# Sharing the S5 input normalisation between the Vector engine and GpSimd, with the reciprocal RMS handed over through SBUF

A Trainium2 kernel in raw Bass, reviewed for correctness before it was run.

## The reference

~~~python
import math
import jax, jax.numpy as jnp
from jax import lax
import numpy as np
D_MODEL = 1024
BATCH = 1
SEQ = 512
DEPTH = 2
DEC_BATCH = 8
DEC_SEQ = 8
PAST_LEN = 4096
PAGE_SIZE = 128
N_MIXERS = 2
N_MLSTM = (DEPTH + 1) // 2
N_S5 = DEPTH // 2
M_HEADS = 8
QK_DIM = D_MODEL // 2
V_DIM = D_MODEL
DK = QK_DIM // M_HEADS
DV = V_DIM // M_HEADS
MLSTM_CHUNK = 64
IN_COLS = 2 * QK_DIM + 2 * V_DIM + 2 * M_HEADS
S5_GROUP = 16
S5_GROUPS = D_MODEL // S5_GROUP
S5_STATE = 64
DT_MIN = 0.001
DT_MAX = 0.1
D_FF = 4 * D_MODEL
EPS = 1e-6
kernel_name = "mlstm_s5_hybrid_decode_step"
def rms_norm(x, g):
    xf = x.astype(jnp.float32)
    y = xf * lax.rsqrt(jnp.mean(xf * xf, axis=-1, keepdims=True) + EPS)
    return (y * g.astype(jnp.float32)).astype(x.dtype)
def sq_relu_mlp(x, w_up, w_down):
    h = jnp.square(jax.nn.relu(jnp.einsum('bld,df->blf', x, w_up)))
    return jnp.einsum('blf,fd->bld', h, w_down)
def mlstm_chunkwise(q, k, v, logi, logf, C0, n0, m0):
    B, L = q.shape[0], q.shape[1]
    cs = math.gcd(L, MLSTM_CHUNK)
    nc = L // cs
    def to_chunks(a):
        a = a.reshape((B, nc, cs) + a.shape[2:])
        return jnp.swapaxes(jnp.moveaxis(a, 1, 0), 2, 3)
    mask = jnp.tril(jnp.ones((cs, cs), dtype=bool))
    def step(carry, xs):
        C, n, m = carry
        qc, kc, vc, li, lf = xs
        b = jnp.cumsum(lf, axis=-1)
        logD = b[..., :, None] - b[..., None, :] + li[..., None, :]
        logD = jnp.where(mask, logD, -jnp.inf)
        inter = b + m[..., None]
        m_t = jnp.maximum(inter, jnp.max(logD, axis=-1))
        w_intra = jnp.exp(logD - m_t[..., None])
        w_inter = jnp.exp(inter - m_t)
        s = jnp.einsum('bhtd,bhsd->bhts', qc, kc) * w_intra
        num = (w_inter[..., None] * jnp.einsum('bhtd,bhde->bhte', qc, C)
               + jnp.einsum('bhts,bhse->bhte', s, vc))
        den = w_inter * jnp.einsum('bhtd,bhd->bht', qc, n) + jnp.sum(s, axis=-1)
        den = jnp.maximum(jnp.abs(den), jnp.exp(-m_t))
        h = num / den[..., None]
        m_new = m_t[..., -1]
        decay = jnp.exp(b[..., -1] + m - m_new)
        ws = jnp.exp(b[..., -1:] - b + li - m_new[..., None])
        C_new = decay[..., None, None] * C + jnp.einsum('bhs,bhsd,bhse->bhde', ws, kc, vc)
        n_new = decay[..., None] * n + jnp.einsum('bhs,bhsd->bhd', ws, kc)
        return (C_new, n_new, m_new), h
    xs = (to_chunks(q), to_chunks(k), to_chunks(v), to_chunks(logi), to_chunks(logf))
    (C, n, m), h = lax.scan(step, (C0, n0, m0), xs)
    h = jnp.moveaxis(jnp.swapaxes(h, 2, 3), 0, 1).reshape(B, L, M_HEADS, DV)
    return h, C, n, m
def mlstm_mixer(x, w_in, b_i, b_f, head_g, w_out, C0, n0, m0):
    B, L, _ = x.shape
    f32 = jnp.float32
    proj = jnp.einsum('bld,de->ble', x, w_in).astype(f32)
    q, k, v, o, gi, gf = jnp.split(
        proj, [QK_DIM, 2 * QK_DIM, 2 * QK_DIM + V_DIM, 2 * QK_DIM + 2 * V_DIM,
               2 * QK_DIM + 2 * V_DIM + M_HEADS], axis=-1)
    q = q.reshape(B, L, M_HEADS, DK)
    k = k.reshape(B, L, M_HEADS, DK) * (DK ** -0.5)
    v = v.reshape(B, L, M_HEADS, DV)
    logi = gi + b_i.astype(f32)
    logf = jax.nn.log_sigmoid(gf + b_f.astype(f32))
    h, C, n, m = mlstm_chunkwise(q, k, v, logi, logf,
                                 C0.astype(f32), n0.astype(f32), m0.astype(f32))
    h = h * lax.rsqrt(jnp.mean(h * h, axis=-1, keepdims=True) + EPS)
    h = h.reshape(B, L, V_DIM) * head_g.astype(f32) * jax.nn.sigmoid(o)
    out = jnp.einsum('ble,ed->bld', h.astype(x.dtype), w_out)
    return out, C, n, m
def s5_mixer(x, lam_re, lam_im, log_dt, b_re, b_im, c_re, c_im, d_skip, w_glu, h0_re, h0_im):
    B, L, _ = x.shape
    f32 = jnp.float32
    u = x.astype(f32).reshape(B, L, S5_GROUPS, S5_GROUP)
    dt = jnp.exp(log_dt.astype(f32))[:, None]
    lr, li = lam_re.astype(f32), lam_im.astype(f32)
    mag = jnp.exp(lr * dt)
    a_re, a_im = mag * jnp.cos(li * dt), mag * jnp.sin(li * dt)
    den = lr * lr + li * li
    z_re = a_re - 1.0
    coef_re = (z_re * lr + a_im * li) / den
    coef_im = (a_im * lr - z_re * li) / den
    br, bi = b_re.astype(f32), b_im.astype(f32)
    bb_re = coef_re[..., None] * br - coef_im[..., None] * bi
    bb_im = coef_re[..., None] * bi + coef_im[..., None] * br
    bu_re = jnp.einsum('blgc,gpc->blgp', u, bb_re)
    bu_im = jnp.einsum('blgc,gpc->blgp', u, bb_im)
    a_re_s = jnp.broadcast_to(a_re[None, None], (1, L, S5_GROUPS, S5_STATE))
    a_im_s = jnp.broadcast_to(a_im[None, None], (1, L, S5_GROUPS, S5_STATE))
    def combine(e1, e2):
        a1r, a1i, b1r, b1i = e1
        a2r, a2i, b2r, b2i = e2
        return (a1r * a2r - a1i * a2i, a1r * a2i + a1i * a2r,
                a2r * b1r - a2i * b1i + b2r, a2r * b1i + a2i * b1r + b2i)
    acr, aci, bcr, bci = lax.associative_scan(combine, (a_re_s, a_im_s, bu_re, bu_im), axis=1)
    h0r = h0_re.astype(f32)[:, None]
    h0i = h0_im.astype(f32)[:, None]
    h_re = acr * h0r - aci * h0i + bcr
    h_im = acr * h0i + aci * h0r + bci
    y = (jnp.einsum('gcp,blgp->blgc', c_re.astype(f32), h_re)
         - jnp.einsum('gcp,blgp->blgc', c_im.astype(f32), h_im)
         + d_skip.astype(f32).reshape(S5_GROUPS, S5_GROUP) * u)
    y = jax.nn.gelu(y.reshape(B, L, D_MODEL)).astype(x.dtype)
    ag = jnp.einsum('bld,de->ble', y, w_glu)
    a, g = jnp.split(ag, 2, axis=-1)
    out = a * jax.nn.sigmoid(g)
    return out, h_re[:, -1], h_im[:, -1]
def trunk(x, mC, mn, mm, sre, sim, p):
    new_C, new_n, new_m, new_re, new_im = [], [], [], [], []
    for layer in range(DEPTH):
        j = layer // N_MIXERS
        h = rms_norm(x, p['norm_mix_g'][layer])
        if layer % N_MIXERS == 0:
            out, C, n, m = mlstm_mixer(h, p['mlstm_w_in'][j], p['mlstm_b_i'][j], p['mlstm_b_f'][j],
                                       p['mlstm_head_norm_g'][j], p['mlstm_w_out'][j],
                                       mC[j], mn[j], mm[j])
            new_C.append(C)
            new_n.append(n)
            new_m.append(m)
        else:
            out, hr, hi = s5_mixer(h, p['s5_lambda_re'][j], p['s5_lambda_im'][j], p['s5_log_dt'][j],
                                   p['s5_b_re'][j], p['s5_b_im'][j], p['s5_c_re'][j], p['s5_c_im'][j],
                                   p['s5_d'][j], p['s5_w_glu'][j], sre[j], sim[j])
            new_re.append(hr)
            new_im.append(hi)
        x = x + out.astype(x.dtype)
        x = x + sq_relu_mlp(rms_norm(x, p['norm_ffn_g'][layer]),
                            p['ffn_w_up'][layer], p['ffn_w_down'][layer]).astype(x.dtype)
    y = rms_norm(x, p['norm_final_g'])
    return (y, jnp.stack(new_C), jnp.stack(new_n), jnp.stack(new_m),
            jnp.stack(new_re), jnp.stack(new_im))
def setup_inputs(seed: int = 0) -> dict:
    key = jax.random.key(seed)
    ks = jax.random.split(key, 32)
    f32 = jnp.float32
    nrm = lambda k, shape, s: jax.random.normal(k, shape, f32) * s
    lam_re = -0.5 + nrm(ks[0], (N_S5, S5_GROUPS, S5_STATE), 0.01)
    lam_im = (math.pi * jnp.arange(S5_STATE, dtype=f32))[None, None] + nrm(ks[1], (N_S5, S5_GROUPS, S5_STATE), 0.01)
    log_dt = jax.random.uniform(ks[2], (N_S5, S5_GROUPS), f32, math.log(DT_MIN), math.log(DT_MAX))
    b_f = jnp.linspace(3.0, 6.0, M_HEADS, dtype=f32)[None] + nrm(ks[3], (N_MLSTM, M_HEADS), 0.1)
    return {
        'x_prompt': nrm(ks[4], (BATCH, SEQ, D_MODEL), 1.0),
        'x_sample': nrm(ks[5], (DEC_BATCH, DEC_SEQ, D_MODEL), 1.0),
        'state_mlstm_C': nrm(ks[6], (N_MLSTM, DEC_BATCH, M_HEADS, DK, DV), 0.5),
        'state_mlstm_n': nrm(ks[7], (N_MLSTM, DEC_BATCH, M_HEADS, DK), 0.5),
        'state_mlstm_m': nrm(ks[8], (N_MLSTM, DEC_BATCH, M_HEADS), 0.5),
        'state_s5_re': nrm(ks[9], (N_S5, DEC_BATCH, S5_GROUPS, S5_STATE), 0.3),
        'state_s5_im': nrm(ks[10], (N_S5, DEC_BATCH, S5_GROUPS, S5_STATE), 0.3),
        'norm_mix_g': 1.0 + nrm(ks[11], (DEPTH, D_MODEL), 0.02),
        'norm_ffn_g': 1.0 + nrm(ks[12], (DEPTH, D_MODEL), 0.02),
        'norm_final_g': 1.0 + nrm(ks[13], (D_MODEL,), 0.02),
        'mlstm_w_in': nrm(ks[14], (N_MLSTM, D_MODEL, IN_COLS), D_MODEL ** -0.5),
        'mlstm_b_i': -1.0 + nrm(ks[15], (N_MLSTM, M_HEADS), 0.1),
        'mlstm_b_f': b_f,
        'mlstm_head_norm_g': 1.0 + nrm(ks[16], (N_MLSTM, V_DIM), 0.02),
        'mlstm_w_out': nrm(ks[17], (N_MLSTM, V_DIM, D_MODEL), V_DIM ** -0.5),
        's5_lambda_re': lam_re,
        's5_lambda_im': lam_im,
        's5_log_dt': log_dt,
        's5_b_re': nrm(ks[18], (N_S5, S5_GROUPS, S5_STATE, S5_GROUP), (2 * S5_GROUP) ** -0.5),
        's5_b_im': nrm(ks[19], (N_S5, S5_GROUPS, S5_STATE, S5_GROUP), (2 * S5_GROUP) ** -0.5),
        's5_c_re': nrm(ks[20], (N_S5, S5_GROUPS, S5_GROUP, S5_STATE), S5_STATE ** -0.5),
        's5_c_im': nrm(ks[21], (N_S5, S5_GROUPS, S5_GROUP, S5_STATE), S5_STATE ** -0.5),
        's5_d': nrm(ks[22], (N_S5, D_MODEL), 1.0),
        's5_w_glu': nrm(ks[23], (N_S5, D_MODEL, 2 * D_MODEL), D_MODEL ** -0.5),
        'ffn_w_up': nrm(ks[24], (DEPTH, D_MODEL, D_FF), D_MODEL ** -0.5),
        'ffn_w_down': nrm(ks[25], (DEPTH, D_FF, D_MODEL), D_FF ** -0.5),
    }
def reference(x_prompt, x_sample, state_mlstm_C, state_mlstm_n, state_mlstm_m, state_s5_re, state_s5_im,
              norm_mix_g, norm_ffn_g, norm_final_g, mlstm_w_in, mlstm_b_i, mlstm_b_f, mlstm_head_norm_g,
              mlstm_w_out, s5_lambda_re, s5_lambda_im, s5_log_dt, s5_b_re, s5_b_im, s5_c_re, s5_c_im,
              s5_d, s5_w_glu, ffn_w_up, ffn_w_down):
    params = dict(norm_mix_g=norm_mix_g, norm_ffn_g=norm_ffn_g, norm_final_g=norm_final_g,
                  mlstm_w_in=mlstm_w_in, mlstm_b_i=mlstm_b_i, mlstm_b_f=mlstm_b_f,
                  mlstm_head_norm_g=mlstm_head_norm_g, mlstm_w_out=mlstm_w_out,
                  s5_lambda_re=s5_lambda_re, s5_lambda_im=s5_lambda_im, s5_log_dt=s5_log_dt,
                  s5_b_re=s5_b_re, s5_b_im=s5_b_im, s5_c_re=s5_c_re, s5_c_im=s5_c_im,
                  s5_d=s5_d, s5_w_glu=s5_w_glu, ffn_w_up=ffn_w_up, ffn_w_down=ffn_w_down)
    f32 = jnp.float32
    bp = x_prompt.shape[0]
    z_C = jnp.zeros((N_MLSTM, bp, M_HEADS, DK, DV), f32)
    z_n = jnp.zeros((N_MLSTM, bp, M_HEADS, DK), f32)
    z_m = jnp.zeros((N_MLSTM, bp, M_HEADS), f32)
    z_s = jnp.zeros((N_S5, bp, S5_GROUPS, S5_STATE), f32)
    y_prompt, p_C, p_n, p_m, p_re, p_im = trunk(x_prompt, z_C, z_n, z_m, z_s, z_s, params)
    y_sample, s_C, s_n, s_m, s_re, s_im = trunk(x_sample, state_mlstm_C, state_mlstm_n, state_mlstm_m,
                                                state_s5_re, state_s5_im, params)
    return (y_prompt, y_sample, p_C, p_n, p_m, p_re, p_im, s_C, s_n, s_m, s_re, s_im)
_drawn_inputs = setup_inputs
def setup_inputs(seed=0):
    import zlib
    import numpy as np
    out = dict(_drawn_inputs(seed))
    spreads = {}
    factors = {'norm_final_g': 20.376,
     'mlstm_head_norm_g': 14.775,
     's5_lambda_re': 53.981,
     'norm_ffn_g': 4.716,
     's5_c_re': 8.0,
     's5_c_im': 8.0,
     's5_d': 4.923,
     's5_w_glu': 4.305}
    for name, (base, spread) in spreads.items():
        noise = np.random.default_rng([zlib.crc32(name.encode()), seed]).standard_normal(out[name].shape)
        drawn = base * np.exp(spread * noise) if base else spread * noise
        out[name] = __import__('jax').numpy.asarray(drawn.astype(out[name].dtype))
    for name, factor in factors.items():
        out[name] = (out[name] * factor).astype(out[name].dtype)
    return out
~~~

## The kernel before

This version passed the check below.

Parts that the change does not touch are left out, as marked.

~~~python
from contextlib import ExitStack
import numpy as np
import concourse.bass as bass
from concourse import mybir
ALU = mybir.AluOpType
ACT = mybir.ActivationFunctionType
F32 = mybir.dt.float32
F32R = mybir.dt.float32r
P = 128
D = 1024
KT = D // P
B = 8
T = 8
TS = B * T
L = 512
N = TS + L
HN = N // 2
COLS = N // T
NB = L // P
H = 8
DK = 64
DV = 128
E1 = DV + 1
GATE_ROW = 96 + 16
FF = 4
G = 64
GC = 16
SP = 64
GP = G // 2
EPS = 1e-6
PAD = (T - 1) * GC
TAPS = PAD + T * GC
TWO_PI_HI = 6.28125
TWO_PI_LO = 0.0019353071795864769
MAGIC = 12582912.0
I_QKVO = 1
I_OUT = 25
I_FFN = (33, 97)
I_GLU = 81
HID0 = (8, 56)
N_SLABS = 129
SLABS_F = 8
PAIRS_F = 4
SPLITS = 4
PRODUCTS = 7
UP = (33, 41, 97, 105, 113, 121)
PLAIN = (49, 65)
BEHIND = (41, 49, 105, 113, 121)
# ... lines 49 to 73 left out
def build(nc, x_prompt, x_sample, st_C, st_n, st_m, st_re, st_im, g_mix, g_ffn, g_fin, w_in, b_i, b_f,
          g_head, w_out, lam_re, lam_im, log_dt, b_re, b_im, c_re, c_im, s5_d, w_glu, w_up, w_down,
          y_prompt, y_sample, p_C, p_n, p_m, p_re, p_im, s_C, s_n, s_m, s_re, s_im):
    d_taps = nc.dram_tensor("d_taps", (D, TAPS), F32, kind="Internal").ap()
    d_ub = nc.dram_tensor("d_ub", (H, L), F32, kind="Internal").ap()
    d_u = nc.dram_tensor("d_u", (T, GC, G, COLS), F32, kind="Internal").ap()
    d_y = nc.dram_tensor("d_y", (D, T, COLS), F32, kind="Internal").ap()
# ... lines 81 to 86 left out
    with ctx:
        def sb(name, shape, dt=F32, stack=None):
            return (stack or ctx).enter_context(nc.sbuf_tensor(name, shape, dt))
# ... lines 90 to 93 left out
        R = sb("R", [P, N])
# ... lines 95 to 125 left out
        with ExitStack() as mixer:
# ... lines 127 to 133 left out
            OT = sb("OT", [P, 5, E1], stack=mixer)
# ... lines 135 to 138 left out
            CP = sb("CP", [DK, 2, DV], stack=mixer)
            TK = sb("TK", [P, 5, P], stack=mixer)
            EX = sb("EX", [P, 5, 96], stack=mixer)
            SEL = sb("SEL", [8, H, P], stack=mixer)
            Msk = sb("Msk", [TS, TS], stack=mixer)
            MB = sb("MB", [TS, B], stack=mixer)
# ... lines 145 to 152 left out
        with ExitStack() as s5_mem:
            EC = sb("EC", [P, GP, SP], stack=s5_mem)
            ES = sb("ES", [P, GP, SP], stack=s5_mem)
            bb = sb("bb", [P, 2, GP, GC], stack=s5_mem)
            PW = sb("PW", [P, 3, T + 1, GP], stack=s5_mem)
            CA = sb("CA", [P, 2, GP, T + 1, GC], stack=s5_mem)
            CT = CA[:].rearrange("p r g j c -> p (r g j c)")
# ... lines 160 to 171 left out
            with ExitStack() as buf_mem:
                buf_mem.enter_context(nc.sbuf_tensor("rbuf_tbuf", [P, 2, N], F32))
                hB = sb("hB", [P, 8, HN], stack=buf_mem)
            rowsel = ptmp[:, 0, 0:11 * GC]
            with ExitStack() as s5_run:
                GS = sb("GS", [P, 2, 4, T * GC], stack=s5_run)
                gtmp = sb("gtmp", [P, 4, T * GC], stack=s5_run)
                rot = sb("rot", [P, 2, 4, SP], stack=s5_run)
                rho = sb("rho", [P, 2, 4, SP], stack=s5_run)
                Hst = sb("Hst", [P, 2, 2, 4, COLS + 1], stack=s5_run)
                hP = sb("hP", [P, 2, GP], stack=s5_run)
                R2 = sb("R2", [P, COLS], stack=s5_run)
            with ExitStack() as glu_mem:
                gbuf = sb("gbuf", [P, N], stack=glu_mem)
# ... lines 186 to 188 left out
        E = qkvo[:, 16 - KT:16, :].rearrange("p a n -> p (a n)")[:, 0:4032].rearrange("p (s n) -> p s n", s=3)
# ... lines 190 to 195 left out
        with ExitStack() as s5_a:
            U2 = sb("U2", [P, G, COLS], stack=s5_a)
            with ExitStack() as un_mem:
                unat = sb("unat", [P, 6, N], stack=un_mem)
                GT0 = sb("GT0", [P, 8, P], stack=un_mem)
        GT = (GT0[:], unat[:, 2:4].rearrange("p a n -> p (a n)")[:, 0:8 * P].rearrange("p (g m) -> p g m", g=8))
        hN = unat[:, 4, 0:2 * B * GP].rearrange("p (r b g) -> p r b g", r=2, b=B)
        yv = [acc[:], sqb[:]] + [U2[:, 8 * k:8 * k + 8, :].rearrange("p g b -> p (g b)") for k in range(6)]
        taps_pair = [late[:, j // 2, 4 * (j % 2):4 * (j % 2) + 4].rearrange("p a n -> p (a n)")[:, 0:16 * P]
                     .rearrange("p (g m) -> p g m", g=16) for j in range(4)]
# ... lines 206 to 214 left out
        ps = ctx.enter_context(nc.psum_tensor("ps", [P, 8, 512], F32))
        XB = (0, 2, 4, 6, 2, 4, 6, 2)
# ... lines 217 to 245 left out
        def sems(names):
            return [ctx.enter_context(nc.semaphore(n)) for n in names.split()]
# ... lines 248 to 273 left out
        (bb_done, pool_pre, taps_done, kt_act, taps_set, taps_out, h0_act) = sems(
            "bb_done pool_pre taps_done kt_act taps_set taps_out h0_act")
        (u_ready, y7_out, row_sel, r2_pe, r2_act, r2_ready, un_ready) = sems(
            "u_ready y7_out row_sel r2_pe r2_act r2_ready un_ready")
        (s5_set, gs_ready, gt_done, gt_ready, v_done, h_ready, cols_ready, hst_ready, sy_done, yev_ready) = sems(
            "s5_set gs_ready gt_done gt_ready v_done h_ready cols_ready hst_ready sy_done yev_ready")
# ... lines 280 to 285 left out
        blk_in, ub_in, raw_in, ps_free, c_in, c_out, y2_out = (
            [ctx.enter_context(nc.semaphore(f"{n}{s}")) for s in range(2)]
            for n in ("blk_in", "ub_in", "raw_in", "ps_free", "c_in", "c_out", "y2_out"))
        u2_in = [ctx.enter_context(nc.semaphore(f"u2_in{j}")) for j in range(4)]
        mt_in = [ctx.enter_context(nc.semaphore(f"mt_in{j}")) for j in range(4)]
        u_out = yn_in = [ctx.enter_context(nc.semaphore(f"u_out_yn_in{k}")) for k in range(KT)]
# ... lines 292 to 349 left out
        X_SLABS = {1: (I_OUT, 1), 2: (I_FFN[0] + 40, 1), 3: (I_GLU + 1, 2)}
# ... lines 351 to 355 left out
                base += step * q
                eng.wait_ge(ps_free[base % 2], base // 2 + 1 + step * j)
        def prep_hi(act, q, j, stage, n, v):
            wait_x(act, stage, q, j)
            k = q + 2 * j
            nc.scalar.activation(tile(xg_hi, k), tile(x, k), ACT.Identity,
                                 scale=gain(v, k)).then_inc(xhi_done, 1)
        def prep_lo(dve, k, n, v):
            dve.wait_ge(xhi_done, KT * n + 1 + k)
            nc.vector.scalar_tensor_tensor(tile(xg_lo, k), tile(x, k), gain(v, k), tile(xg_hi, k).bitcast(F32),
                                           ALU.mult, ALU.subtract).then_inc(xg_ready, 1)
        ACC0 = (0, 0, 8, 15, 23, 28)
        def square_sums(pool, stage):
            n0 = ACC0[stage]
            wait_x(pool, stage, 0)
            nc.gpsimd.tensor_tensor(acc[:], x[:, 0], x[:, 0], ALU.mult).then_inc(acc_done, 1)
            for k in range(1, ACC0[stage + 1] - n0):
                pool.wait_ge(acc_done, n0 + k)
                wait_x(pool, stage, k)
                nc.gpsimd.tensor_tensor(sqb[:], x[:, k], x[:, k], ALU.mult).then_inc(sq_done, 1)
                pool.wait_ge(sq_done, n0 - (stage - 1) + k)
                nc.gpsimd.tensor_tensor(acc[:], acc[:], sqb[:], ALU.add).then_inc(acc_done, 1)
        def last_squares(dve, stage):
            wait_x(dve, stage, KT - 1)
            nc.vector.tensor_tensor(R[:], x[:, KT - 1], x[:, KT - 1], ALU.mult).then_inc(sq7_done, 1)
        GB = (6, 6, 2, 2, 2, 2, 2, 2)
        A2 = ps[:, 0].rearrange("p (r q c) -> p r q c", r=2, q=4)
        R2P = ps[:, 1, 0:COLS]
        Y_TILES = {6: (0, 1), 7: (2, 3), 8: (4, 5, 6, 7)}
        Y_GROUPS = ((0, 1), (2, 3), (4, 5), (6,), (7,))
        YB = (0, 2, 6, 0, 2)
        FILL = {0: 16, 6: 10, 7: 10}
        OFF = [0, 512, 1024, 896]
        block = ctx.enter_context(nc.Block())
        @block.sync
        def _(sp):
            sp.dma_start(vrow[0:2 * KT, :], g_mix.rearrange("v (k p) -> (v k) p", p=P)).then_inc(x_in, 16)
            for hf, arrived in enumerate((x_in, x2_in)):
                c = slice(hf * D // 2, (hf + 1) * D // 2)
                sp.dma_start(xtok[:, 1:5, c], x_prompt[0].rearrange("(i p) d -> p i d", p=P)[:, :, c]).then_inc(arrived, 16)
                sp.dma_start(xtok[0:TS, 0, c], x_sample.rearrange("b t d -> (b t) d")[:, c]).then_inc(arrived, 16)
                load_slab(sp, hf, 0, slab_in[:, :, 24 * P + 16 - P:24 * P + 16] if hf == 0 else slab_in[:, :, 0:P])
            for b4 in range(4):
                for b2 in range(2):
                    sp.dma_start(nrow[b4 * 8:b4 * 8 + 8, b2 * DK:(b2 + 1) * DK],
                                 st_n[0, 2 * b4 + b2]).then_inc(nrow_in, 16)
            with nc.allow_non_contiguous_dma(reason="80 numbers"):
                sp.dma_start(gs[:, M0:M0 + B], st_m[0].rearrange("b h -> h b")).then_inc(gate_in, 16)
                sp.dma_start(gs[:, BI:BI + 1], b_i.rearrange("a h -> h a")).then_inc(gate_in, 16)
                sp.dma_start(gs[:, BF:BF + 1], b_f.rearrange("a h -> h a")).then_inc(gate_in, 16)
            for ri, a in enumerate((c_re, c_im)):
                for dup in range(2):
                    sp.dma_start(craw[:, ri, :, dup, :],
                                 a[0].rearrange("(k g) c p -> (g c) k p", g=8)).then_inc(craw_in, 16)
            load_slab(sp, 2, 0, slab_in[:, :, P:2 * P])
            load_slab(sp, 3, 0, slab_in[:, :, 2 * P:3 * P])
            with sp.Fori(0, 10) as j:
                for q in range(2):
                    load_slab(sp, 4 + q, j, slab_in[:, :, bass.ds((3 + q) * P + j * (2 * P), P)])
            sp.wait_ge(m_ready, 1)
            sp.dma_start(d_ub, qkvo[0:8, 24, TS:N]).then_inc(ub_out, 16)
            def load_u_row(h):
                if h < 2:
                    sp.wait_ge(ub_out, 16)
                else:
                    sp.wait_ge(exp_done, h - 1)
                sp.dma_start(Ub[h % 2], d_ub[h:h + 1, :].to_broadcast([P, L])).then_inc(ub_in[h % 2], 16)
            load_slab(sp, 24, 0, slab_in[:, :, 23 * P:24 * P])
            load_u_row(0)
# ... lines 425 to 530 left out
            def load_u(j):
                for k in (2 * j, 2 * j + 1):
                    sp.wait_ge(u_out[k], 16 * T)
                g = slice(16 * j, 16 * j + 16)
                sp.dma_start(U2[:, g, :], d_u.rearrange("i c g b -> (i c) g b")[:, g]).then_inc(u2_in[j], 16)
            def store_u(k):
                sp.wait_ge(u_ready, k + 1)
                for i in range(T):
                    t = T - 1 - i
                    sp.dma_start(d_u[i, :, 8 * k:8 * k + 8].rearrange("c g b -> g c b"),
                                 unat[:, k % 6, t * COLS:(t + 1) * COLS]).then_inc(u_out[k], 16)
            for k in range(KT):
                if k < 6:
# ... lines 544 to 566 left out
            def store_y(n, steps):
                first, last = Y_GROUPS[n][0], Y_GROUPS[n][-1]
                sp.wait_ge(yev_ready, last + 1)
                for i in steps:
                    sp.dma_start(d_y[first * P:(last + 1) * P].rearrange("(g c) t b -> t c g b", c=GC)[i],
                                 U2[i * GC:(i + 1) * GC, 8 * first:8 * last + 8, :]).then_inc(y2_out[n % 2], 16)
            def fetch_y(n):
                if n == 4:
# ... lines 575 to 617 left out
        def _(pool):
# ... lines 619 to 643 left out
            own.link(nc.gpsimd.tensor_copy(Msk[:].rearrange("s (b t) -> s b t", b=B),
                                           MB[:].unsqueeze(2).to_broadcast([TS, B, T])))
            nc.gpsimd.affine_select(out=Msk[:], in_=Msk[:], compare_op=ALU.is_ge, fill=0.0, base=0,
                                    pattern=[[1, TS]], channel_multiplier=-1).then_inc(att_const, 1)
# ... lines 648 to 663 left out
            def keys(h):
# ... lines 665 to 668 left out
                own.link(nc.gpsimd.tensor_tensor(Kws[0:TS, s, 0, :], Ktok[0:TS, 0, h // 2, kc],
                                                 EX[0:TS, 0, h:h + 1].to_broadcast([TS, DK]), ALU.mult))
                own.link(nc.gpsimd.tensor_tensor(Kws[:, s, 1:5, :], Ktok[:, 1:5, h // 2, kc],
                                                 EX[:, 1:5, h:h + 1].to_broadcast([P, NB, DK]), ALU.mult))
                nc.gpsimd.tensor_tensor(Kblk[:, s], Kws[0:TS, s, 0, :].unsqueeze(1).to_broadcast([TS, B, DK]),
                                        MB[:].unsqueeze(2).to_broadcast([TS, B, DK]), ALU.mult).then_inc(kws_ready, 1)
            pool.wait_ge(ex_ready, 2)
            own.link(nc.gpsimd.tensor_scalar(EX[:, :, 0:H], EX[:, :, 0:H], DK ** -0.5, None, ALU.mult))
# ... lines 677 to 680 left out
            es = Es.rearrange("s (h t) -> s h t", h=H)
            nc.gpsimd.tensor_tensor(es, es, Msk[:].unsqueeze(1).to_broadcast([TS, H, TS]), ALU.mult).then_inc(es_ready, 1)
            def sample_queries(h):
                pool.wait_ge(p_masked, h + 1)
# ... lines 685 to 717 left out
            pool.wait_ge(w_ready, split_no(PLAIN[0] + 1))
            one = lambda n, w: s5s[:, n, :].unsqueeze(2).to_broadcast([P, GP, w])
            nc.gpsimd.tensor_copy(EC[:, :, 0], s5s[:, COS8, :])
            own.link(nc.gpsimd.tensor_copy(ES[:, :, 0], s5s[:, SIN8, :]))
            n = 1
            while n < SP:
                step = [t[:, :, n - 1:n].to_broadcast([P, GP, n]) for t in (EC, ES)]
                tmp = [CT[:, i * GP * 32:i * GP * 32 + GP * n].rearrange("p (g c) -> p g c", c=n) for i in range(2)]
                cmul(EC[:, :, n:2 * n], ES[:, :, n:2 * n], (EC[:, :, 0:n], ES[:, :, 0:n]), step, tmp)
# ... lines 727 to 731 left out
            for m in (1, 2, 4):
                step = [PW[:, i, m:m + 1, :].to_broadcast([P, m, GP]) for i in range(2)]
                tmp = [ptmp[:, i, 0:m * GP].rearrange("p (m g) -> p m g", m=m) for i in range(2)]
                cmul(PW[:, 0, m + 1:2 * m + 1, :], PW[:, 1, m + 1:2 * m + 1, :],
# ... lines 736 to 742 left out
            own.link(nc.gpsimd.tensor_tensor(dsel, braw_row[:, 64:80], braw_row[:, 80:96], ALU.add))
            own.link(nc.gpsimd.tensor_tensor(dterm, dsel.unsqueeze(1).to_broadcast([P, KT, GC]),
                                             vec[:, V_SKIP, :].unsqueeze(2).to_broadcast([P, KT, GC]), ALU.mult))
            for k in range(KT):
                g = slice(4 * k, 4 * k + 4)
                c = [cT[:, ri, g, :].unsqueeze(2).to_broadcast([P, 4, T + 1, GC]) for ri in range(2)]
                a = [PW[:, v, :, g].rearrange("p j g -> p g j").unsqueeze(3).to_broadcast([P, 4, T + 1, GC]) for v in range(3)]
                tmp = [ptmp[:, i].rearrange("p (g j c) -> p g j c", g=4, c=GC) for i in range(2)]
                t = nc.gpsimd.tensor_tensor
# ... lines 752 to 757 left out
            def gains(k, tmp=gtmp[:]):
                g = slice(4 * k, 4 * k + 4)
                v = [bb[:, ri, g, :].unsqueeze(2).to_broadcast([P, 4, T, GC]) for ri in range(2)]
                a = [PW[:, ri, 0:T, g].rearrange("p j g -> p g j").unsqueeze(3).to_broadcast([P, 4, T, GC]) for ri in range(2)]
                gs = gains_by[k % 2]
                re, im, tmp = (t.rearrange("p g (j c) -> p g j c", c=GC) for t in (gs[:, 0], gs[:, 1], tmp))
                t = nc.gpsimd.tensor_tensor
                if k:
                    pool.wait_ge(gs_ready, k)
                if k >= 2:
                    pool.wait_ge(gt_done, k - 1)
                t(re, v[0], a[0], ALU.mult)
                own.link(t(tmp, v[1], a[1], ALU.mult))
                own.link(t(re, re, tmp, ALU.subtract))
                t(im, v[0], a[1], ALU.mult)
                own.link(t(tmp, v[1], a[0], ALU.mult))
                t(im, im, tmp, ALU.add).then_inc(gs_ready, 1)
            gains(0, braw_row.rearrange("p (q c) -> p q c", q=4))
            pool.wait_ge(slab_done, product_no(PLAIN[1] + 7))
            own.link(nc.gpsimd.memset(bblk[:], 0.0))
            own.link(nc.gpsimd.memset(ktap[:, :, 0:PAD], 0.0))
            for g2 in range(2):
                hf = slice(g2 * SP, (g2 + 1) * SP)
                last = nc.gpsimd.tensor_copy(bblk[hf, :, :, g2, :], bb[hf])
            last.then_inc(bb_done, 1)
            pool.wait_ge(bb_done, 1)
            pool.wait_ge(hid_ready, HID0[1] - KT)
            gains(1)
            gains(2)
            pool.wait_ge(kt_act, 2)
            own_tap = ktap[:, :, PAD:PAD + GC]
            nc.gpsimd.tensor_tensor(own_tap, own_tap, dterm, ALU.add).then_inc(taps_set, 1)
            own.link(nc.gpsimd.memset(rowsel, 0.0))
            nc.gpsimd.memset(rowsel[:, 7 * GC:8 * GC], 1.0).then_inc(row_sel, 1)
            square_sums(pool, 2)
            pool.wait_ge(r2_pe, 1)
            own.link(nc.gpsimd.memset(Hst[:, :, :, :, B:B + 1], 0.0))
            nc.gpsimd.memset(rho[:, :, :, 0:1], 0.0).then_inc(s5_set, 1)
            for k in range(3, KT):
                gains(k)
            pool.wait_ge(h_ready, KT)
            pool.wait_ge(gt_done, KT)
            pool.wait_ge(gs_ready, KT)
            a8 = [PW[:, ri, T:T + 1, :].to_broadcast([P, B, GP]) for ri in range(2)]
            tmp = [GS[:, i // 2, 2 * (i % 2):2 * (i % 2) + 2, :].rearrange("p a b -> p (a b)").rearrange("p (b g) -> p b g", b=B)
                   for i in range(4)]
            cmul(tmp[2], tmp[3], a8, (h0[:, 0], h0[:, 1]), tmp)
            for ri in range(2):
                last = nc.gpsimd.tensor_tensor(hN[:, ri], hN[:, ri], tmp[2 + ri], ALU.add)
                if not ri:
                    own.link(last)
            last.then_inc(pool_pre, 1)
            pool.wait_ge(pool_pre, 1)
            square_sums(pool, 3)
            squares = hB[:].rearrange("p (s h) c -> p s (h c)", h=2)
            pool.wait_ge(sq0_done, 2)
            nc.gpsimd.tensor_tensor(acc[:], squares[:, 0], squares[:, 1], ALU.add).then_inc(acc_done, 1)
            for k in range(2, 6):
                pool.wait_ge(sq0_done, 1 + k)
                pool.wait_ge(acc_done, ACC0[4] + k - 1)
                nc.gpsimd.tensor_tensor(acc[:], acc[:], squares[:, k % 4], ALU.add).then_inc(acc_done, 1)
        @block.scalar
        def _(act):
            own = Steps(act, act_step)
            for v, a in ((V_FFN0, g_ffn), (V_HEAD, g_head), (V_SKIP, s5_d)):
                n = a.shape[0] * KT
                act.dma_start(vrow[v * KT:v * KT + n, :], a.rearrange("v (k p) -> (v k) p", p=P)).then_inc(vec_in, 16)
            act.dma_start(vrow[V_FIN * KT:(V_FIN + 1) * KT, :], g_fin.rearrange("(k p) -> k p", p=P)).then_inc(vec_in, 16)
            act.dma_start(lg[:, 0, :], lam_re[0].rearrange("(a b) p -> a (b p)", b=2)).then_inc(lam_in, 16)
            act.dma_start(lg[:, 1, :], lam_im[0].rearrange("(a b) p -> a (b p)", b=2)).then_inc(lam_in, 16)
            act.dma_start(dt2[:, 0, :], log_dt[0].rearrange("(a b) -> a b", b=2)).then_inc(lam_in, 16)
            act.wait_ge(const_done, 2)
            nc.scalar.activation(fin[:, 0:1], eps[:], ACT.Sqrt)
# ... lines 831 to 1072 left out
                    p = 4 * b + j + 1
                    a11_hi(p)
                    s12_hi(p)
                    s34_hi(p)
                    a2_hi(p)
                    if b == 5:
                        for k in (2 * j, 2 * j + 1):
                            final_tile(k)
                if b < 5:
                    up_hi(UP[b] + 8)
                    up_hi(UP[b] + 9)
            act.wait_ge(out_done, 16 * 11)
            for s in range(2):
                act.wait_ge(c_out[s], 16 * 3 * 4)
            for b in range(2):
                block_act(b)
            plain_act()
            def y_hi(k):
                act.wait_ge(yn_in[k], 16 * T + 16)
                nc.scalar.activation(blocks(hid_hi[:, k]), steps(yv[k]), ACT.Copy).then_inc(hhi_done, 1)
            act.wait_ge(r2_pe, 1)
            nc.scalar.activation(R2[:], ps[:, 6, 0:COLS], ACT.Sqrt, bias=eps[:, 0:1], scale=1.0 / D).then_inc(r2_act, 1)
            def columns(k):
                g, s = slice(4 * k, 4 * k + 4), k % 2
                if k >= 2:
                    act.wait_ge(hst_ready, k - 1)
                    nc.scalar.activation(hP[:, :, 4 * k - 8:4 * k - 4], Hst[:, s, :, :, COLS], ACT.Copy)
                nc.scalar.activation(rho[:, s, :, 1:SP], s5s[:, MAG8, g].unsqueeze(2).to_broadcast([P, 4, SP - 1]), ACT.Copy)
                if k >= 2:
                    act.wait_ge(sy_done, k - 1)
                nc.scalar.activation(Hst[:, s, :, :, 0:B], h0[:, :, :, g].rearrange("p r b g -> p r g b"),
                                     ACT.Copy).then_inc(cols_ready, 1)
            act.wait_ge(s5_set, 1)
            columns(0)
            columns(1)
            split_hi(act, I_GLU, 0)
            split_hi(act, I_GLU + 1, 0)
            for i in range(KT + 1):
                if 0 < i < KT - 1:
                    gains_out(i + 1)
                if i:
                    k = i - 1
                    act.wait_ge(sy_done, k + 1)
                    if k + 2 < KT:
                        columns(k + 2)
                    nc.scalar.activation(U2[:, 8 * k:8 * k + 8, :].rearrange("p (q a) b -> p a q b", a=2),
                                         ps[:, 6:8, 0:4 * COLS].rearrange("p a (q b) -> p a q b", q=4),
                                         ACT.Gelu_apprx_tanh).then_inc(yev_ready, 1)
                    if k == KT - 1:
                        act.wait_ge(yev_ready, KT)
                        for n in range(4, T):
                            act.dma_start(d_y[k * P:(k + 1) * P].rearrange("(g c) t b -> t c g b", c=GC)[n],
                                          U2[n * GC:(n + 1) * GC, 8 * k:8 * k + 8, :]).then_inc(y7_out, 16)
                if i == KT:
                    act.wait_ge(hst_ready, KT)
                    for k in range(KT - 2, KT):
                        last = nc.scalar.activation(hP[:, :, 4 * k:4 * k + 4], Hst[:, k % 2, :, :, COLS], ACT.Copy)
                    last.then_inc(cols_ready, 1)
                for k in Y_TILES.get(i, ()):
                    y_hi(k)
            act.wait_ge(ssend_pe, 1)
            nc.scalar.activation(srow[:].rearrange("p a b -> p (a b)"), ps[:, 4, :], ACT.Copy)
            nc.scalar.activation(prow[:], ps[0:2 * GP, 5, 0:P], ACT.Copy).then_inc(ssend_rows, 1)
            with act.Fori(0, 4) as j:
                for q in range(2):
# ... lines 1138 to 1157 left out
        def _(dve):
            own = Steps(dve, dve_step)
            V = nc.vector
# ... lines 1161 to 1193 left out
            dve.wait_ge(token_norm, 2)
            V.tensor_tensor(diag0, ident[0:TS, 0:TS], rt[0:TS, 0:1].to_broadcast([TS, TS]), ALU.mult)
            V.tensor_tensor(diag, ident[:].unsqueeze(1).to_broadcast([P, NB, P]),
                            rt[:, 1:5].unsqueeze(2).to_broadcast([P, NB, P]), ALU.mult).then_inc(token_norm, 1)
            def scale_in(base, j, t):
                s = base % 2
# ... lines 1200 to 1207 left out
            dve.wait_ge(lam_act, 1)
            dtb = dt2[:, 1, :].unsqueeze(2).to_broadcast([GP, 2, SP])
            for r in range(2):
                last = V.tensor_tensor(lg[:, 2 + r, :].rearrange("a (b p) -> a b p", b=2),
# ... lines 1212 to 1252 left out
            own.link(V.tensor_tensor(gw[:, GT2, 0:TS].rearrange("h (b t) -> h b t", b=B),
                                     Q4[0:8, 0:TS].rearrange("h (b t) -> h b t", b=B),
                                     u[:, T - 1:TS:T].unsqueeze(2).to_broadcast([8, B, T]), ALU.add))
            own.link(V.tensor_scalar(gw[:, GT2, TS:N], Q4[0:8, TS:N], u[:, N - 1:N], None, ALU.add))
            V.tensor_copy(Q4[32:40, :], gw[:, GT2, :])
            V.tensor_scalar(Q4[64:72, :], gw[:, MM, :], -1.0, None, ALU.mult)
            own.link(V.tensor_tensor(gw[:, GT1, 0:TS].rearrange("h (b t) -> h b t", b=B),
                                     u[:, 0:TS].rearrange("h (b t) -> h b t", b=B),
                                     gs[:, M0:M0 + B].unsqueeze(2).to_broadcast([8, B, T]), ALU.add))
            V.tensor_tensor(gs[:, DEC:DEC + B], u[:, T - 1:TS:T], gs[:, M0:M0 + B], ALU.add).then_inc(m_ready, 1)
            V.tensor_copy(Q4[96:104, 0:TS], gw[:, GT1, 0:TS]).then_inc(q4_ready, 1)
# ... lines 1264 to 1308 left out
            V.tensor_tensor(gw[:, LF, 0:64].rearrange("k (h b) -> k h b", h=H),
                            ident[0:8, 0:8].unsqueeze(2).to_broadcast([8, H, B]),
                            gs[:, DEC:DEC + B].unsqueeze(1).to_broadcast([8, H, B]), ALU.mult).then_inc(dec_rhs, 1)
            with dve.Fori(4, 10) as j:
                pair_in(j)
# ... lines 1314 to 1370 left out
            V.tensor_tensor(Es.rearrange("s (h t) -> s h t", h=H), ps[0:TS, 7, :].rearrange("s (h t) -> s h t", h=H),
                            TK[0:TS, 0, 0:H].unsqueeze(2).to_broadcast([TS, H, TS]), ALU.add).then_inc(us_arg, 1)
            dve.wait_ge(us_arg, 1)
            V.tensor_scalar(Es, Es, 0.0, None, ALU.min).then_inc(us_arg, 1)
# ... lines 1375 to 1387 left out
            def normed(h):
                dve.wait_ge(rstd_ready, h + 1)
                own.link(V.tensor_tensor(st5[:, 7, :], st5[:, 5, :], st5[:, 1, :], ALU.mult))
                V.tensor_tensor(Htok[:], OT[:, :, 0:DV], st5[:, 7, :].unsqueeze(2).to_broadcast([P, 5, DV]),
                                ALU.mult).then_inc(htok_ready, 1)
            for h in range(H + 1):
# ... lines 1394 to 1483 left out
            def add_product(p, n):
                j = p % 4
                X, Y, Z = 4 + p % 2, 6, 7
# ... lines 1487 to 1588 left out
            plain_dve()
            dve.wait_ge(r2_act, 1)
            V.reciprocal(R2P, R2[:]).then_inc(r2_ready, 1)
            dve.wait_ge(r2_ready, 1)
            def normalised(k):
                dve.wait_ge(u2_in[k // 2], 16)
                u = U2[:, 8 * k:8 * k + 8, :]
                V.tensor_tensor(u, u, R2P.unsqueeze(1).to_broadcast([P, 8, COLS]), ALU.mult).then_inc(un_ready, 1)
            normalised(0)
            normalised(1)
            def states(k):
                g, s = slice(4 * k, 4 * k + 4), k % 2
                c, sn = (e[:, g].unsqueeze(1).to_broadcast([P, 2, 4, SP]) for e in (EC, ES))
                v = ps[:, 4:6, 0:4 * COLS].rearrange("p r (q c) -> p r q c", q=4)
                flat = lambda ap: ap.rearrange("p q c -> p (q c)")
                dve.wait_ge(v_done, k + 1)
                if k:
                    dve.wait_ge(hst_ready, k)
                V.tensor_tensor(rot[:], v[:, :, :, B:COLS], c, ALU.mult)
                V.tensor_tensor(A2, v[:, :, :, B:COLS], sn, ALU.mult)
                if k == 0:
                    dve.wait_ge(u_out[4], 16 * T)
                V.tensor_copy(hN[:, :, :, g].rearrange("p r b g -> p r g b"), v[:, :, :, 0:B]).then_inc(h_ready, 1)
                dve.wait_ge(h_ready, k + 1)
                V.tensor_tensor(A2[:, 1], rot[:, 0], A2[:, 1], ALU.add)
                own.link(V.tensor_tensor(A2[:, 0], rot[:, 1], A2[:, 0], ALU.subtract))
                dve.wait_ge(cols_ready, k + 1)
                V.tensor_tensor_scan(flat(A2[:, 1]), flat(rho[:, s]), flat(A2[:, 1]), 0.0, ALU.mult, ALU.add)
                own.link(V.tensor_tensor_scan(flat(A2[:, 0]), flat(rho[:, s]), flat(A2[:, 0]), 0.0, ALU.mult, ALU.add))
                own.link(V.tensor_tensor(rot[:], A2, c, ALU.mult))
                own.link(V.tensor_tensor(A2, A2, sn, ALU.mult))
                if k >= 2:
                    dve.wait_ge(sy_done, k - 1)
                V.tensor_tensor(Hst[:, s, 0, :, B + 1:], rot[:, 1], A2[:, 0], ALU.subtract)
                V.tensor_tensor(Hst[:, s, 1, :, B + 1:], rot[:, 0], A2[:, 1], ALU.add).then_inc(hst_ready, 1)
            def y_lo(k):
                dve.wait_ge(hhi_done, HID0[1] - KT + 1 + k)
                dve.wait_ge(sy_done, 6 if k < 4 else 8)
                V.tensor_tensor(blocks(hid_lo[:, k]), steps(yv[k]), blocks(hid_hi[:, k].bitcast(F32)), ALU.subtract).then_inc(hid_ready, 1)
            dve.wait_ge(s5_set, 1)
            for i in range(KT):
                states(i)
                if i + 2 < KT:
                    normalised(i + 2)
            for i in range(2):
                split_lo(dve, I_GLU + i, 0)
                for k in range(4 * i, 4 * i + 4):
                    y_lo(k)
            with dve.Fori(0, 4) as j:
                for q in range(2):
                    base = I_GLU + 2 * q
                    split_lo(dve, base + 2, 2 * j)
                    dve.wait_ge(ps_free[1], base // 2 + 1 + 2 * j)
                    V.tensor_scalar(sbuf[:], gbuf[:], 1.0, 0.5, ALU.add, ALU.mult).then_inc(sig_done, 1)
                    split_lo(dve, base + 3, 2 * j)
                    dve.wait_ge(sig_done, 1 + q + 2 * j)
                    dve.wait_ge(slab_done, product_no(base) + 1 + 4 * j)
                    V.tensor_tensor(halves(tb2[:]), slab_ps(0), halves(sbuf[:]), ALU.mult).then_inc(glu_done, 1)
                    dve.wait_ge(glu_done, 1 + q + 2 * j)
                    k = q + 2 * j
                    V.tensor_tensor(tile(x, k), tile(x, k), tb2[:], ALU.add).then_inc(ps_free[0], 1)
                    prep_lo(dve, k, 2, V_FFN1)
            for b in range(2, 6):
                block_dve(b)
            last_squares(dve, 4)
            dve.wait_ge(fin_act, 1)
            V.reciprocal(fin[0:TS, 0:1], fin[0:TS, 0:1])
            V.reciprocal(fin[:, 1:5], fin[:, 1:5]).then_inc(fin_ready, 1)
            dve.wait_ge(fin_ready, 1)
            for i in range(5):
                n = TS if i == 0 else P
                dve.wait_ge(yt_done, i + 1)
                V.tensor_scalar(finished[i][:, 512:1024], ps[0:n, YB[i] + 1, :], fin[0:n, i:i + 1], None, ALU.mult).then_inc(y_dve, 1)
        @block.tensor
        def _(pe):
# ... lines 1664 to 1933 left out
            def block_pe(b):
# ... lines 1935 to 1951 left out
                for j in range(4):
                    p = 4 * b + j
                    X, Y, Z = (ps[:, b, 0:HN] for b in (4 + p % 2, 6, 7))
# ... lines 1955 to 1993 left out
            def block_sums(k):
                s = k % 2
                pe.wait_ge(gt_ready, k + 1)
                if k:
                    pe.wait_ge(h_ready, k)
                pe.wait_ge(un_ready, k + 1)
                for q in range(4):
                    for ri in range(2):
                        for g2 in range(2):
                            hf = slice(g2 * SP, (g2 + 1) * SP)
                            last = nc.tensor.matmul(ps[hf, 4 + ri, q * COLS:(q + 1) * COLS], GT[s][:, 4 * ri + q, hf],
                                                    U2[:, 8 * k + 2 * q + g2, :], start=True, stop=True)
                last.then_inc(v_done, 1)
            def keep_busy(n):
                for _ in range(n):
                    nc.tensor.transpose(ps[:, 7, 4 * COLS:4 * COLS + P], ident[:], ident[:])
            def own_taps(k):
                if k:
# ... lines 2012 to 2014 left out
                for q in range(4):
                    for g2 in range(2):
                        for hf in (slice(0, 64), slice(64, P)):
                            nc.tensor.matmul(ps[hf, 6 + g2, q * COLS:(q + 1) * COLS], taps_of[k][:, 2 * q + g2, hf],
                                             U2[:, 8 * k + 2 * q + g2, :], start=(q == 0), stop=False, skip_group_check=True)
            def state_taps(k):
                s = k % 2
                pe.wait_ge(hst_ready, k + 1)
                pe.wait_ge(cols_ready, k + 1)
                for q in range(4):
                    for ri in range(2):
                        for g2 in range(2):
                            st = slice(g2 * SP, (g2 + 1) * SP)
                            last = nc.tensor.matmul(ps[:, 6 + g2, q * COLS:(q + 1) * COLS],
                                                    CA[st, ri, 4 * k + q, 1:T + 1, :].rearrange("p j c -> p (j c)"),
                                                    Hst[st, s, ri, q, 0:COLS], start=False, stop=(ri == 1 and q == 3), skip_group_check=True)
                last.then_inc(sy_done, 1)
            pe.wait_ge(acc_done, ACC0[3])
            pe.wait_ge(row_sel, 1)
            pe.wait_ge(gt_ready, 2)
            for a in (acc, R):
                if a is R:
                    pe.wait_ge(sq7_done, 1)
                for i in range(T):
                    hf, c = slice(i // 4 * 64, i // 4 * 64 + 64), (7 - i % 4) * GC
                    last = nc.tensor.matmul(ps[hf, 6, 0:COLS], rowsel[:, c:c + 64], a[:, T - 1 - i::T],
                                            start=(i % 4 == 0 and a is acc), stop=(i % 4 == 3 and a is R))
            last.then_inc(r2_pe, 1)
            pe.wait_ge(ps_free[0], I_GLU // 2 + 1)
            pe.wait_ge(ps_free[1], I_GLU // 2)
            pe.wait_ge(h0_act, 1)
            pe.wait_ge(r2_act, 1)
            keep_busy(14)
            for i in range(KT + 1):
# ... lines 2049 to 2099 left out
_INS = ['x_prompt', 'x_sample', 'state_mlstm_C', 'state_mlstm_n', 'state_mlstm_m', 'state_s5_re', 'state_s5_im',
# ... lines 2101 to 2103 left out
_OUTS = [(1, L, D), (B, T, D), (1, 1, H, DK, DV), (1, 1, H, DK), (1, 1, H), (1, 1, G, SP), (1, 1, G, SP),
         (1, B, H, DK, DV), (1, B, H, DK), (1, B, H), (1, B, G, SP), (1, B, G, SP)]
def kernel(**inputs):
# ... lines 2107 to 2110 left out
    for name in _INS:
        a = np.ascontiguousarray(inputs[name])
        arrays[f"in_{name}"] = a
        args.append(nc.dram_tensor(f"in_{name}", a.shape, mybir.dt.from_np(a.dtype), kind="ExternalInput").ap())
    for i, shape in enumerate(_OUTS):
        args.append(nc.dram_tensor(f"out_{i}", shape, F32, kind="ExternalOutput").ap())
# ... lines 2117 to 2120 left out
~~~

## The change

The Vector engine is the busy engine of the S5 phase, so the last two of the eight input-normalisation multiplies move to GpSimd, which has room once its gain tables are built. GpSimd cannot read PSUM, where the reciprocal RMS `R2P` lives, so ScalarE copies it into `R2`, whose square root has been consumed by then. `r2_act` reaching 2 announces the copy. `un_ready` still counts the eight normalised tiles in order, the first `POOL_U` from the Vector engine and the rest from GpSimd.

~~~diff
--- before.py
+++ after.py
@@ -384,8 +384,9 @@
         Y_TILES = {6: (0, 1), 7: (2, 3), 8: (4, 5, 6, 7)}
         Y_GROUPS = ((0, 1), (2, 3), (4, 5), (6,), (7,))
         YB = (0, 2, 6, 0, 2)
         FILL = {0: 16, 6: 10, 7: 10}
+        POOL_U = 6
         OFF = [0, 512, 1024, 896]
         block = ctx.enter_context(nc.Block())
         @block.sync
         def _(sp):
@@ -794,8 +795,14 @@
             own.link(nc.gpsimd.memset(Hst[:, :, :, :, B:B + 1], 0.0))
             nc.gpsimd.memset(rho[:, :, :, 0:1], 0.0).then_inc(s5_set, 1)
             for k in range(3, KT):
                 gains(k)
+            pool.wait_ge(r2_act, 2)
+            pool.wait_ge(un_ready, POOL_U)
+            for k in range(POOL_U, KT):
+                pool.wait_ge(u2_in[k // 2], 16)
+                u = U2[:, 8 * k:8 * k + 8, :]
+                nc.gpsimd.tensor_tensor(u, u, R2[:].unsqueeze(1).to_broadcast([P, 8, COLS]), ALU.mult).then_inc(un_ready, 1)
             pool.wait_ge(h_ready, KT)
             pool.wait_ge(gt_done, KT)
             pool.wait_ge(gs_ready, KT)
             a8 = [PW[:, ri, T:T + 1, :].to_broadcast([P, B, GP]) for ri in range(2)]
@@ -1101,8 +1108,10 @@
                 if k >= 2:
                     act.wait_ge(sy_done, k - 1)
                 nc.scalar.activation(Hst[:, s, :, :, 0:B], h0[:, :, :, g].rearrange("p r b g -> p r g b"),
                                      ACT.Copy).then_inc(cols_ready, 1)
+            act.wait_ge(r2_ready, 1)
+            nc.scalar.activation(R2[:], R2P, ACT.Copy).then_inc(r2_act, 1)
             act.wait_ge(s5_set, 1)
             columns(0)
             columns(1)
             split_hi(act, I_GLU, 0)
@@ -1627,9 +1636,9 @@
                 V.tensor_tensor(blocks(hid_lo[:, k]), steps(yv[k]), blocks(hid_hi[:, k].bitcast(F32)), ALU.subtract).then_inc(hid_ready, 1)
             dve.wait_ge(s5_set, 1)
             for i in range(KT):
                 states(i)
-                if i + 2 < KT:
+                if i + 2 < POOL_U:
                     normalised(i + 2)
             for i in range(2):
                 split_lo(dve, I_GLU + i, 0)
                 for k in range(4 * i, 4 * i + 4):
~~~

## The check

The check is the build for the chip, then a run in the instruction-level simulator with its race detector on. The run must end, and the outputs must be finite and agree with the reference within bounds. The ways it can end:

A. it passes
B. a data race: two accesses to the same memory (SBUF, PSUM or DRAM) that nothing orders, a PSUM bank conflict among them
C. a semaphore race: a wait that different increments can meet, or an increment or clear that is not ordered with a wait and can change what the wait sees
D. deadlock or hang: instructions wait on each other for ever, whether the build finds the cycle, the simulator stops, or the run times out
E. NaN or inf turns up in an output or on the way
F. wrong values: finite, but they differ from the reference by more than the check allows
G. a read of memory that was never written or still holds another tile's data, or an access out of bounds
H. the build refuses the kernel: no space, an operand or instruction that the hardware rules do not allow, or a check of the builder such as low-precision accumulation
I. the chip stops the program with an error

## The review, before the run

**PSUM bank 1, the least trusted place.** `R2P = ps[:, 1, 0:COLS]` is written by `V.reciprocal(R2P, R2[:]).then_inc(r2_ready, 1)`. DVE then waits for `r2_ready` and runs `normalised(0)` and `normalised(1)`, which read R2P. The new ScalarE code waits for the same count and runs `nc.scalar.activation(R2[:], R2P, ACT.Copy)`.

Both are ordered after the write, but nothing orders them against each other. DVE reaches `states(0)`'s `cols_ready` wait only after the first two normalisations, and ScalarE posts that count after its copy. So tiles 2 to 5 are ordered and tiles 0 and 1 are not.

This is a read beside a read, so no value depends on the order. The Trainium skill's PSUM page counts read against read in one bank and quadrant as a collision on silicon. Whether the race detector reports a pair with no write is the open question. An ordinary happens-before check, even widened to a bank, needs one writer.

**Later writes of bank 1.** The visible S5 matmuls use banks 4 to 7, `GB` names 6 and 2, and A2 is bank 0. Any later PE reuse of bank 1 follows `state_taps(0)`, which waits for `cols_ready` 1, posted after the copy. DVE's last R2P read, tile 5, precedes `un_ready` 6. Safe.

**R2.** ScalarE writes the square root, DVE reads it in the reciprocal, and ScalarE overwrites it after `r2_ready`, so the write-after-read is ordered. GpSimd reads it after `pool.wait_ge(r2_act, 2)`. R2 now lives longer. By the visible shapes it sits about 3792 floats into `s5_run`, beyond the 3456 of `buf_mem`. The visible `gbuf` use comes in the GLU phase, after `sy_done` 8 and hence after GpSimd's reads.

**r2_act.** Only ScalarE increments it, to 1 and then 2. DVE and PE wait for 1, GpSimd for 2. Safe.

**un_ready.** DVE now calls `normalised` for 0, 1 and then `i + 2 < 6`, which gives 2 to 5: six increments. GpSimd waits for 6 before adding 7 and 8. PE waits for `k + 1`, at most 8. No GpSimd increment can satisfy a wait meant for a DVE tile.

**U2 tiles 6 and 7.** The load of group block 3 covers 48 to 63, and GpSimd waits for `u2_in[3]` at 16 for both tiles. PE reads them in `block_sums` after `un_ready` 7 and 8. ScalarE's Gelu overwrites them after `sy_done`, so GpSimd's write is ordered through PE. The `yv` views cover only U2 groups 0 to 47. Safe.

**Deadlock.** GpSimd reaches the new code after `gains(7)`, which needs `gt_done` 6, the transposes of tile 5. PE needs `un_ready` 7 only in `block_sums(6)`, which also needs `gt_ready` 7, so tiles up to 6 were transposed earlier. `un_ready` 6 needs `states(3)`, which needs `v_done` 4 and nothing from the two moved tiles. GpSimd's wait for `h_ready` 8 stands after both multiplies. ScalarE's wait for `r2_ready` needs only the reciprocal, which needs `r2_act` 1, already posted. No cycle.

**Lost ordering.** DVE no longer posts counts 7 and 8, but `block_sums` takes the release of banks 4 and 5 from `h_ready`, and `state_taps` has its own `hst_ready` wait. Neither leaned on `un_ready`.

**Operands and numerics.** GpSimd gets two SBUF float32 inputs, with the `unsqueeze(1).to_broadcast` form it uses elsewhere, shape [P, 8, 72]. The in-place multiply is elementwise. A float32 Copy out of PSUM preserves the values and the product is the same float32 multiply. Nothing unwritten is read.

The counts and data dependencies close. What remains is the unordered read pair on bank 1. No write takes part, so a pass is somewhat likelier than a report.

A 0.55, B 0.35, C 0.03, D 0.03, E 0.005, F 0.015, G 0.01, H 0.005, I 0.005.

Forecast: A

## The result

The version failed with a data race.

~~~text
PsumBankConflict: PSUM bank conflict (core 0): DVE READ(ps) and the earlier Activation READ(ps) both use PSUM bank 1, partitions 0-31, and nothing orders them: the earlier instruction is Activation instruction #406 and engine DVE is only synchronized with Activation instructions through #405. Two engines may not access one 2048-byte PSUM bank within the same 32-partition quadrant at the same time, reads included and whether or not their bytes overlap (here partitions 0-127 on Activation and 0-127 on DVE): the bank is one single-ported RAM per partition and the hardware does not arbitrate. On trn2 the NEFF runs to completion and NRT reports TRAINIUM_NC_ERROR_TYPE_PSUM_COLLISION (NRT_EXEC_COMPLETED_WITH_ERR, code 1004), a colliding read can return corrupted data and a colliding Activation or DVE write is mostly dropped; measured for every pairing of a PE write, an Activation read or write and a DVE read or write in one block, clean across quadrants and across banks. Order the two with a semaphore wait, or put them on different banks. (neuron-cc's scheduler fences such pairs, in a pass concourse does not run; Tile serializes the accesses to each PSUM bank.)
Prior Instruction I-2176 : ACT Activation wait:S[r2_ready]>=1 out=[dt.float32@R2_set:[[72, 128], [1, 72]]] in=[dt.float32@ps_set+512:[[4096, 128], [1, 72]], 0, 1, 0] func=ActivationFunctionType.Copy  update:S[r2_act]++1
Current Instruction I-4289 : DVE TensorTensor wait:S[u2_in0]>=16 out=[dt.float32@U2_set:[[4608, 128], [1, 576]]] in=[dt.float32@U2_set:[[4608, 128], [1, 576]], dt.float32@ps_set+512:[[4096, 128], [0, 8], [1, 72]]] op=AluOpType.mult  update:S[un_ready]++1
Prior Instruction Traceback:
  File
~~~

## The repair

A later version passed the same check. Against the failing version:

~~~diff
--- before.py
+++ after.py
@@ -374,19 +374,18 @@
                 wait_x(pool, stage, k)
                 nc.gpsimd.tensor_tensor(sqb[:], x[:, k], x[:, k], ALU.mult).then_inc(sq_done, 1)
                 pool.wait_ge(sq_done, n0 - (stage - 1) + k)
                 nc.gpsimd.tensor_tensor(acc[:], acc[:], sqb[:], ALU.add).then_inc(acc_done, 1)
         def last_squares(dve, stage):
             wait_x(dve, stage, KT - 1)
             nc.vector.tensor_tensor(R[:], x[:, KT - 1], x[:, KT - 1], ALU.mult).then_inc(sq7_done, 1)
         GB = (6, 6, 2, 2, 2, 2, 2, 2)
         A2 = ps[:, 0].rearrange("p (r q c) -> p r q c", r=2, q=4)
-        R2P = ps[:, 1, 0:COLS]
         Y_TILES = {6: (0, 1), 7: (2, 3), 8: (4, 5, 6, 7)}
         Y_GROUPS = ((0, 1), (2, 3), (4, 5), (6,), (7,))
         YB = (0, 2, 6, 0, 2)
         FILL = {0: 16, 6: 10, 7: 10}
         POOL_U = 6
         OFF = [0, 512, 1024, 896]
         block = ctx.enter_context(nc.Block())
         @block.sync
         def _(sp):
@@ -790,19 +789,19 @@
             nc.gpsimd.tensor_tensor(own_tap, own_tap, dterm, ALU.add).then_inc(taps_set, 1)
             own.link(nc.gpsimd.memset(rowsel, 0.0))
             nc.gpsimd.memset(rowsel[:, 7 * GC:8 * GC], 1.0).then_inc(row_sel, 1)
             square_sums(pool, 2)
             pool.wait_ge(r2_pe, 1)
             own.link(nc.gpsimd.memset(Hst[:, :, :, :, B:B + 1], 0.0))
             nc.gpsimd.memset(rho[:, :, :, 0:1], 0.0).then_inc(s5_set, 1)
             for k in range(3, KT):
                 gains(k)
-            pool.wait_ge(r2_act, 2)
+            pool.wait_ge(r2_ready, 1)
             pool.wait_ge(un_ready, POOL_U)
             for k in range(POOL_U, KT):
                 pool.wait_ge(u2_in[k // 2], 16)
                 u = U2[:, 8 * k:8 * k + 8, :]
                 nc.gpsimd.tensor_tensor(u, u, R2[:].unsqueeze(1).to_broadcast([P, 8, COLS]), ALU.mult).then_inc(un_ready, 1)
             pool.wait_ge(h_ready, KT)
             pool.wait_ge(gt_done, KT)
             pool.wait_ge(gs_ready, KT)
             a8 = [PW[:, ri, T:T + 1, :].to_broadcast([P, B, GP]) for ri in range(2)]
@@ -1103,20 +1102,18 @@
                 g, s = slice(4 * k, 4 * k + 4), k % 2
                 if k >= 2:
                     act.wait_ge(hst_ready, k - 1)
                     nc.scalar.activation(hP[:, :, 4 * k - 8:4 * k - 4], Hst[:, s, :, :, COLS], ACT.Copy)
                 nc.scalar.activation(rho[:, s, :, 1:SP], s5s[:, MAG8, g].unsqueeze(2).to_broadcast([P, 4, SP - 1]), ACT.Copy)
                 if k >= 2:
                     act.wait_ge(sy_done, k - 1)
                 nc.scalar.activation(Hst[:, s, :, :, 0:B], h0[:, :, :, g].rearrange("p r b g -> p r g b"),
                                      ACT.Copy).then_inc(cols_ready, 1)
-            act.wait_ge(r2_ready, 1)
-            nc.scalar.activation(R2[:], R2P, ACT.Copy).then_inc(r2_act, 1)
             act.wait_ge(s5_set, 1)
             columns(0)
             columns(1)
             split_hi(act, I_GLU, 0)
             split_hi(act, I_GLU + 1, 0)
             for i in range(KT + 1):
                 if 0 < i < KT - 1:
                     gains_out(i + 1)
                 if i:
@@ -1591,24 +1588,24 @@
                         s12_lo(p + 1)
                     add_product(p, 6)
                 add_product(4 * b + 3, 7)
                 if b < 5:
                     up_lo(UP[b] + 9)
             for b in range(2):
                 block_dve(b)
             plain_dve()
             dve.wait_ge(r2_act, 1)
-            V.reciprocal(R2P, R2[:]).then_inc(r2_ready, 1)
+            V.reciprocal(R2[:], R2[:]).then_inc(r2_ready, 1)
             dve.wait_ge(r2_ready, 1)
             def normalised(k):
                 dve.wait_ge(u2_in[k // 2], 16)
                 u = U2[:, 8 * k:8 * k + 8, :]
-                V.tensor_tensor(u, u, R2P.unsqueeze(1).to_broadcast([P, 8, COLS]), ALU.mult).then_inc(un_ready, 1)
+                V.tensor_tensor(u, u, R2[:].unsqueeze(1).to_broadcast([P, 8, COLS]), ALU.mult).then_inc(un_ready, 1)
             normalised(0)
             normalised(1)
             def states(k):
                 g, s = slice(4 * k, 4 * k + 4), k % 2
                 c, sn = (e[:, g].unsqueeze(1).to_broadcast([P, 2, 4, SP]) for e in (EC, ES))
                 v = ps[:, 4:6, 0:4 * COLS].rearrange("p r (q c) -> p r q c", q=4)
                 flat = lambda ap: ap.rearrange("p q c -> p (q c)")
                 dve.wait_ge(v_done, k + 1)
                 if k:
~~~

## Which parts matter

Each of these was run through the same check:

- only the part of the repair at lines 799 to 799 (from `pool.wait_ge(r2_act, 2)`) of the failing version: failed with a data race, as before
- only the part of the repair at lines 1112 to 1113 (from `act.wait_ge(r2_ready, 1)`) of the failing version: deadlocked ("DeadlockException: Deadlock detected! / simulate(): machine quiescent with 40 timeline(s) still parked — deadlock: /   core 0 I-1280: parked on SemWait { wait: SyncWait { sync_type: semaphore, id: 197, ant_name: Some("r2_act"), wait_mode: sem_ge_imm, wait_value: Some(2), wait_reg: None }, receive_overhead_ns: 8 }")
- only the part of the repair at lines 1600 to 1600 (from `V.reciprocal(R2P, R2[:]).then_inc(r2_ready, 1)`) of the failing version: failed with a data race, as before
- only the part of the repair at lines 1605 to 1605 (from `V.tensor_tensor(u, u, R2P.unsqueeze(1).to_broadcast([P, 8, COLS]), ALU`) of the failing version: failed with a data race ("RaceCondition: Single-core race (core 0) / READ(R2) without proper synchronization with prior op WRITE(R2) which is Activation instruction #406, but this READ is only synchronized with Activation instructions through #405. / Prior Instruction I-2176 : ACT Activation wait:S[r2_ready]>=1 out=[dt.float32@R2_set:[[72, 128], [1, 72]]] in=[dt.float32@ps_set+512:[[4096, 128], [1, 72]], 0, 1, 0] func=ActivationFunctionType.Copy  update:S[r2_act]++1")
- the repair without its part at lines 383 to 383 (from `R2P = ps[:, 1, 0:COLS]`) of the failing version: passed the check
- the repair without its part at lines 799 to 799 (from `pool.wait_ge(r2_act, 2)`) of the failing version: deadlocked ("DeadlockException: Deadlock detected! / simulate(): machine quiescent with 40 timeline(s) still parked — deadlock: /   core 0 I-1280: parked on SemWait { wait: SyncWait { sync_type: semaphore, id: 197, ant_name: Some("r2_act"), wait_mode: sem_ge_imm, wait_value: Some(2), wait_reg: None }, receive_overhead_ns: 8 }")

## Why

**The fault.** The change adds a second reader of PSUM bank 1, on another engine, and lets both readers start from the same event.

DVE writes the reciprocal with `V.reciprocal(R2P, R2[:]).then_inc(r2_ready, 1)`, where `R2P = ps[:, 1, 0:COLS]`. That one increment releases two engines:

- DVE passes its own `dve.wait_ge(r2_ready, 1)` and runs `normalised(0)` and `normalised(1)`, each multiplying by R2P.
- ScalarE passes the new `act.wait_ge(r2_ready, 1)` and runs `nc.scalar.activation(R2[:], R2P, ACT.Copy)`.

Each read is ordered after the write, but neither is ordered against the other. DVE's next wait that ScalarE meets after the copy is `cols_ready` in `states(0)`, and both multiplies come before it.

The message fits this. Offset 512 in `ps` is the first float of bank 1. I-2176 is the copy, since it waits on `r2_ready` and increments `r2_act`. I-4289 waits on `u2_in0`, which fits tiles 0 and 1; its U2 output is printed without an offset, so it is tile 0 (tile 1 would start 8 × 72 = 576 floats in). DVE knows ScalarE through #405. In the printed code the instruction just before the copy is the square root, whose `r2_act` increment DVE awaited. The copy, #406, is not covered.

**The repair.** The reciprocal is computed in place, `V.reciprocal(R2[:], R2[:])`. DVE multiplies by R2 from SBUF, the ScalarE copy is gone, and GpSimd waits for `r2_ready`. Nothing in this handover touches bank 1 any more, so the repair is a cure: the conflicting access is gone. R2 is written by ScalarE, rewritten by DVE after `r2_act` 1, and read by DVE and GpSimd after `r2_ready` 1.

**What the runs of parts show.**

- Lines 1112 to 1113 alone, dropping the copy, deadlock. GpSimd's wait for `r2_act` 2 stands after its last `gains(k)` and before its two multiplies. The second increment came from the deleted copy, after ScalarE's square root, so nothing posts it any more.
- Line 799 alone leaves the copy in place and fails as before. The rest of the repair without line 799 deadlocks on `r2_act` 2. The deletion of the copy therefore needs the old wait for `r2_act` 2 to go as well.
- Line 1600 alone fails as before: ScalarE and DVE both still read R2P.
- Line 1605 alone exchanges the bank conflict for a plain race. DVE then reads R2 with nothing ordering that read against the copy's write, again #406 against #405.
- Without line 383 the repair passes, so deleting the definition of `R2P` is only tidying.

**What is not settled.** Lines 799 and 1112 to 1113 together, without 1600 and 1605, were not run. By the code that would remove the conflict but leave the square root in R2, so GpSimd would multiply tiles 6 and 7 by the RMS instead of its reciprocal. Keeping the copy and making DVE wait for `r2_act` 2 before `normalised(0)` would also order the pair; not run.

## On a chip

It can do harm: the Trainium skill's PSUM page measured a ScalarE read beside a VectorE read of one bank and quadrant as a collision, with error status 1004, and reports that colliding readers mostly get wrong data, a smaller share of it for smaller footprints. Here that needs the copy and one of the first two multiplies to overlap in time, which the code permits. No chip run of this kernel is shown, so how often they would meet is not known.

## The review in hindsight

The review found the exact pair. It named bank 1 as the least trusted place, said that tiles 0 and 1 are unordered against the copy while 2 to 5 are covered by `cols_ready`, and recalled that such reads collide on silicon. It still forecast A with B at 0.35.

The step that went wrong is "An ordinary happens-before check, even widened to a bank, needs one writer." That is a guess about the checker, and it decided the letter. The description of B counts "a PSUM bank conflict among them", and the hardware rule the review had just cited includes read against read. A bank-conflict check that follows the hardware cannot ask for a writer. With those two facts beside `act.wait_ge(r2_ready, 1)` and `dve.wait_ge(r2_ready, 1)`, B was the better forecast before any run.

"This is a read beside a read, so no value depends on the order" also sits badly with the page it cites, which reports wrong data from colliding reads. No run contradicts its other counts of semaphores and dependencies.

## What to carry to other kernels

When a change gives a second engine access to a PSUM bank, order that access against every access of any other engine to the same bank and quadrant, reads included. Two engines released by one semaphore value are each ordered after the producer, but that value does not order them against each other. If several engines need a small result, putting it in SBUF, as the repair does, avoids the bank altogether. When a handover is removed, move every wait that counted its increment, or the waiter can park for ever, as here.
